# A change to a kernel

A Trainium2 kernel in Tile. Each change is traced through the code before it is run; then its result is given, and at the end why.

## The inputs

From the reference program:

~~~python
D_MODEL = 1024
BATCH = 1
SEQ = 2048
DEPTH = 1
N_META = 16
D_MIX = D_MODEL
CONV_WIDTH = D_MIX // 4
HG_WIDTH = D_MIX // 2
HG_HEAD_DIM = 128
HG_HEADS = HG_WIDTH // HG_HEAD_DIM
POOL_WIDTH = D_MIX - CONV_WIDTH - HG_WIDTH
POOL_WINDOWS = (2, 4, 8, 16)
POOL_GROUPS = len(POOL_WINDOWS)
POOL_GROUP_DIM = POOL_WIDTH // POOL_GROUPS
SHORT_CONV_K = 3
FFN_CONV_K = 3
D_FF = 2816
CHUNK = 64
D_IN = 3 * CONV_WIDTH + 4 * HG_WIDTH + POOL_WIDTH
ALPHA = (2 * DEPTH) ** 0.25
BETA = (8 * DEPTH) ** -0.25
LN_EPS = 1e-5
RMS_EPS = 1e-6
F_FLOOR = 1e-30
SPLIT_SIZES = (CONV_WIDTH,) * 3 + (HG_WIDTH,) * 4 + (POOL_WIDTH,)
SPLIT_IDX = tuple(int(s) for s in np.cumsum(SPLIT_SIZES)[:-1])
kernel_name = "hymba_conv_hgrn2_pool_deepnorm"
_first_inputs = setup_inputs
_narrow_inputs = setup_inputs
~~~

The reference program's inputs, by name, type and shape:

~~~text
x: float32 [1, 2048, 1024]
meta_tokens: float32 [16, 1024]
hg_lower_bounds: float32 [1, 512]
w_in: float32 [1, 1024, 3072]
w_conv: float32 [1, 256, 3]
w_pool: float32 [1, 4, 64, 64]
pool_scale: float32 [1, 256]
hg_norm_g: float32 [1, 128]
w_o: float32 [1, 1024, 1024]
ln1_g: float32 [1, 1024]
ln1_b: float32 [1, 1024]
w_up: float32 [1, 1024, 5632]
w_ffn_conv: float32 [1, 5632, 3]
b_ffn_conv: float32 [1, 5632]
w_down: float32 [1, 2816, 1024]
ln2_g: float32 [1, 1024]
ln2_b: float32 [1, 1024]
~~~

## The kernel

This version passes the check below.

~~~python
import math
from collections import deque
from contextlib import ExitStack
import concourse.bass as bass
import concourse.tile as tile
from concourse import mybir
from concourse.masks import make_identity
F32 = mybir.dt.float32
F32R = mybir.dt.float32r
U32 = mybir.dt.uint32
AF = mybir.ActivationFunctionType
ALU = mybir.AluOpType
PSUM = bass.MemoryType.PSUM
DRAM = bass.MemoryType.DRAM
P = 128
D = 1024
KT = D // P
SEQ = 2048
NM = 16
TOT = SEQ + NM
NB = 4
TB = SEQ // NB
TT = TB // P
WC = NM + TB
FF = 2816
FT = FF // P
NH = 4
HG = NH * P
T_CB, T_CC, T_CV, T_Q, T_F, T_PV = 0, 2, 4, 6, 10, 14
POOL_WINDOWS = (2, 4, 8, 16)
LEVELS = (2, 4, 8, 16, 32, 64)
ALPHA = 2.0 ** 0.25
LN_EPS = 1e-5
RMS_EPS = 1e-6
F_FLOOR = 1e-30
WORK = 9
AHEAD = 1000
BEHIND = 300
PACE = 1.1
def bcast_rows(row, n):
    return bass.AP(row.tensor, row.offset, [[0, n], row.ap[-1]])
class Common:
    def __init__(self, ctx, tc):
        self.tc, self.nc = tc, tc.nc
        nc = self.nc
        self.const = ctx.enter_context(tc.tile_pool(name="const", bufs=1))
        self.act = ctx.enter_context(tc.tile_pool(name="act", bufs=1))
        self.wpool = ctx.enter_context(tc.tile_pool(name="w", bufs=3))
        self.rows = ctx.enter_context(tc.tile_pool(name="rows", bufs=5))
        self.small = ctx.enter_context(tc.tile_pool(name="small", bufs=2))
        self.ps = ctx.enter_context(tc.tile_pool(name="ps", bufs=8, space=PSUM))
        self.ident = self.const.tile([P, P], F32, name="ident")
        make_identity(nc, self.ident)
        self.eps = self.const.tile([P, 2], F32, name="eps")
        nc.vector.memset(self.eps[:, 0:1], LN_EPS)
        nc.vector.memset(self.eps[:, 1:2], RMS_EPS)
        self.xT_hi = [self.act.tile([P, WC], F32R, name=f"xhi{k}") for k in range(KT)]
        self.xT_lo = [self.act.tile([P, WC], F32R, name=f"xlo{k}") for k in range(KT)]
        self.cat_hi = [self.act.tile([P, WC], F32R, name=f"chi{k}") for k in range(KT)]
        self.cat_lo = [self.act.tile([P, WC], F32R, name=f"clo{k}") for k in range(KT)]
    def bank(self):
        return self.ps.tile([P, 512], F32, tag="bank", name="bank")
    def row_tile(self):
        return self.rows.tile([P, D], F32, tag="row", name="row")
    def split(self, hi, lo, src):
        self.nc.scalar.copy(hi, src)
        self.nc.vector.tensor_sub(lo, src, hi.bitcast(F32))
    def mm3(self, out, a_hi, a_lo, b_hi, b_lo, first, last):
        mm = self.nc.tensor.matmul
        mm(out, lhsT=a_hi, rhs=b_hi, start=first, stop=False)
        mm(out, lhsT=a_hi, rhs=b_lo, start=False, stop=False)
        mm(out, lhsT=a_lo, rhs=b_hi, start=False, stop=last)
    def load_unit(self, src):
        with self.tc.high_priority(offset=AHEAD):
            raw = self.wpool.tile([P, 1024], F32, tag="w_raw", name="w_raw")
            self.nc.sync.dma_start(raw, src)
        for g in range(2):
            with self.tc.high_priority(offset=AHEAD):
                hi = self.wpool.tile([P, 512], F32R, tag="w_hi", name="w_hi")
                lo = self.wpool.tile([P, 512], F32R, tag="w_lo", name="w_lo")
                self.split(hi, lo, raw[:, g * 512:(g + 1) * 512])
            yield g, hi, lo
    def cols_proj(self, unit, pieces):
        banks = [self.bank() for _ in pieces]
        for g, hi, lo in self.load_unit(unit):
            for (c, n), u in zip(pieces, banks):
                for k in range(4 * g, 4 * g + 4):
                    kc = slice((k % 4) * P, (k % 4 + 1) * P)
                    self.mm3(u[:, 0:n], hi[:, kc], lo[:, kc], self.xT_hi[k][:, c:c + n],
                             self.xT_lo[k][:, c:c + n], k == 0, k == KT - 1)
            yield
        return [(u, c, n) for (c, n), u in zip(pieces, banks)]
    def rows_proj(self, a_hi, a_lo, units, tiles, fill=None):
        banks = [self.bank() for _ in tiles]
        kt = len(a_hi)
        if fill:
            next(fill)
        for kk in range(kt // 2):
            for g, hi, lo in self.load_unit(units[kk]):
                k = 2 * kk + g
                if fill:
                    next(fill, None)
                for (c, n), u in zip(tiles, banks):
                    self.mm3(u[0:n], a_hi[k][:, c:c + n], a_lo[k][:, c:c + n], hi, lo, k == 0, k == kt - 1)
                yield
        return [(u, c, n) for (c, n), u in zip(tiles, banks)]
    def take_columns(self, src, first):
        for k in range(KT):
            if k % 2 == 0:
                raw = self.row_tile().rearrange("p (k c) -> p k c", k=2)
                self.nc.scalar.dma_start(raw, src[:, k:k + 2, :])
            if k == 0 and first is not None:
                early = self.small.tile([P, KT * NM], F32, tag="early", name="early", bufs=1)
                self.nc.scalar.dma_start(early, first)
            self.split(self.xT_hi[k][:, NM:], self.xT_lo[k][:, NM:], raw[:, k % 2, :])
            if first is not None:
                self.split(self.xT_hi[k][:, 0:NM], self.xT_lo[k][:, 0:NM], early[:, k * NM:(k + 1) * NM])
            yield
    def transpose_rows(self, src, t0, n, c0):
        nc = self.nc
        r = min(n, P)
        for k in range(KT):
            if k % 2 == 0:
                xs = self.row_tile().rearrange("p (t c) -> p t c", t=TT)
                nc.scalar.dma_start(
                    xs[0:r, 0:n // r, :], src[t0:t0 + n, k * P:(k + 2) * P].rearrange("(t p) c -> p t c", p=r))
            pt = self.bank()
            for t in range(n // r):
                nc.tensor.transpose(
                    pt[:, t * r:(t + 1) * r], xs[0:r, t, (k % 2) * P:(k % 2 + 1) * P], self.ident[0:r, 0:r])
            self.split(self.xT_hi[k][:, c0:c0 + n], self.xT_lo[k][:, c0:c0 + n], pt[:, 0:n])
            yield
    def load_norm(self, g, b):
        self.g_sb = self.const.tile([P, D], F32, tag="ln_g", name="ln_g")
        self.nc.gpsimd.dma_start(self.g_sb, bcast_rows(g, P))
        self.b_sb = self.const.tile([P, D], F32, tag="ln_b", name="ln_b")
        self.nc.gpsimd.dma_start(self.b_sb, bcast_rows(b, P))
    def layer_norm(self, tiles, n):
        with self.tc.high_priority(offset=-BEHIND):
            self.norm_rows(tiles, n)
    def norm_rows(self, tiles, n):
        nc = self.nc
        mv = self.small.tile([P, TT, 2], F32, tag="ln_mv", name="ln_mv")
        for t, r in enumerate(tiles):
            st = self.small.tile([P, 2, 6], F32, tag="ln_st", name="ln_st")
            for h in range(2):
                nc.vector.bn_stats(st[:n, h, :], r[:n, h * 512:(h + 1) * 512])
            nc.vector.bn_aggr(mv[:n, t, :], st[:n])
        rs = self.small.tile([P, TT], F32, tag="ln_rs", name="ln_rs")
        nc.scalar.activation(rs[:n, :len(tiles)], mv[:n, :len(tiles), 1], AF.Sqrt, bias=self.eps[:n, 0:1])
        nc.vector.reciprocal(rs[:n, :len(tiles)], rs[:n, :len(tiles)])
        for t, r in enumerate(tiles):
            nc.vector.scalar_tensor_tensor(r[:n], in0=r[:n], scalar=mv[:n, t, 0:1], in1=self.g_sb[:n],
                                           op0=ALU.subtract, op1=ALU.mult)
            nc.vector.scalar_tensor_tensor(r[:n], in0=r[:n], scalar=rs[:n, t:t + 1], in1=self.b_sb[:n],
                                           op0=ALU.mult, op1=ALU.add)
class Mixers:
    def __init__(self, ctx, cm, lower, w_feat, w_rows, w_conv, w_pool, pool_scale, norm_g, w_o, x, xT, meta,
                 metaT, ln1, x1):
        self.cm, self.nc = cm, cm.nc
        nc, tc = cm.nc, cm.tc
        self.x, self.xT, self.meta, self.metaT, self.ln1, self.x1 = x, xT, meta, metaT, ln1, x1
        self.key_eng = nc.gpsimd
        self.pooled = []
        self.w_feat, self.w_rows, self.w_o = w_feat, w_rows, w_o
        cpool = ctx.enter_context(tc.tile_pool(name="m_const", bufs=1))
        self.ipool = ctx.enter_context(tc.tile_pool(name="m_i", bufs=5))
        self.hpool = ctx.enter_context(tc.tile_pool(name="m_h", bufs=1))
        self.ng = cpool.tile([P, P], F32, name="ng")
        nc.gpsimd.dma_start(self.ng, bcast_rows(norm_g, P))
        self.ctaps = cpool.tile([P, 2, 3], F32, name="ctaps")
        nc.gpsimd.dma_start(self.ctaps, w_conv.rearrange("(j p) k -> p j k", p=P))
        self.pscale = cpool.tile([P, 2], F32, name="pscale")
        nc.gpsimd.dma_start(self.pscale, pool_scale.rearrange("o (j p) -> p (o j)", p=P))
        self.wp = cpool.tile([P, 2, P], F32, name="wp")
        nc.vector.memset(self.wp, 0.0)
        for m in range(2):
            for h in range(2):
                nc.gpsimd.dma_start(self.wp[h * 64:(h + 1) * 64, m, h * 64:(h + 1) * 64], w_pool[2 * m + h])
        self.lower_bounds(cpool, lower)
        self.level_masks(cpool)
        self.cnt = cpool.tile([P, 2, NM], F32, name="cnt")
        for m in range(2):
            nc.gpsimd.iota(self.cnt[:, m, :], pattern=[[1, NM]], base=1, channel_multiplier=0,
                           allow_small_or_imprecise_dtypes=True)
            for h in range(2):
                hs = slice(h * 64, (h + 1) * 64)
                nc.vector.tensor_scalar_min(self.cnt[hs, m, :], self.cnt[hs, m, :],
                                            float(POOL_WINDOWS[2 * m + h]))
        nc.vector.reciprocal(self.cnt, self.cnt)
        self.a_buf = [cpool.tile([P, TT, P], F32, name=f"a{i}") for i in range(2)]
        self.a_meta = cpool.tile([NM, NM], F32, name="a_meta")
        for t in self.a_buf + [self.a_meta]:
            nc.vector.memset(t, 0.0)
        self.inv = cpool.tile([P, WC], F32, name="inv")
        nc.vector.memset(self.inv, 1.0)
        self.state = [cpool.tile([P, P], F32, name=f"state{h}") for h in range(NH)]
        self.chalo = [cpool.tile([P, 2], F32, name=f"chalo{m}") for m in range(2)]
        self.phalo = [cpool.tile([P, NM], F32, name=f"phalo{m}") for m in range(2)]
    def lower_bounds(self, pool, lower):
        nc = self.nc
        depth = lower.shape[0]
        z = pool.tile([P, NH, depth], F32, name="lb_z")
        for l in range(depth):
            nc.gpsimd.dma_start(z[:, :, l], lower[l:l + 1, :].rearrange("o (h p) -> p (o h)", p=P))
        m = pool.tile([P, NH], F32, name="lb_m")
        nc.vector.tensor_reduce(m, z, axis=mybir.AxisListType.X, op=ALU.max)
        for l in range(depth):
            nc.vector.tensor_sub(z[:, :, l], z[:, :, l], m)
        nc.scalar.activation(z, z, AF.Exp)
        nc.vector.tensor_reduce(m, z, axis=mybir.AxisListType.X, op=ALU.add)
        nc.vector.reciprocal(m, m)
        p0 = pool.tile([P, NH], F32, name="lb_p0")
        nc.vector.tensor_mul(p0, z[:, :, 0], m)
        self.lb = pool.tile([P, NH], F32, name="lb")
        nc.vector.tensor_sub(self.lb, p0, p0)
        self.oml = pool.tile([P, NH], F32, name="oml")
        nc.vector.tensor_scalar(self.oml, self.lb, -1.0, 1.0, op0=ALU.mult, op1=ALU.add)
        self.noml = pool.tile([P, NH], F32, name="noml")
        nc.vector.tensor_scalar(self.noml, self.oml, -1.0, None, op0=ALU.mult)
    def level_masks(self, pool):
        nc = self.nc
        self.masks = {}
        for h in (1, 2, 4, 8, 16):
            mk = pool.tile([P, P], F32, name=f"mask{h}")
            nc.gpsimd.memset(mk, 1.0)
            a = P // (2 * h)
            if h > 1:
                v = mk.rearrange("p (a u s) -> p a u s", u=2, s=h)
                nc.gpsimd.memset(v[:, :, 0, :], 0.0)
                t, pat = v[:, :, 1, :], [[1, a], [0, h]]
                tests = [(ALU.is_ge, 0, -2 * h, 1), (ALU.is_gt, h, 2 * h, -1)]
                for op, base, step, sign in tests:
                    nc.gpsimd.affine_select(out=t, in_=t, compare_op=op, fill=0.0, base=base,
                                            pattern=[[step, a], [0, h]], channel_multiplier=sign)
            else:
                v = mk.rearrange("p (a u) -> p a u", u=2)
                tests = [(0, ALU.is_equal, 0, -2, 1), (1, ALU.is_ge, 0, -2, 1), (1, ALU.is_ge, 1, 2, -1)]
                for u, op, base, step, sign in tests:
                    nc.gpsimd.affine_select(out=v[:, :, u], in_=v[:, :, u], compare_op=op, fill=0.0, base=base,
                                            pattern=[[step, a]], channel_multiplier=sign)
            self.masks[h] = mk.bitcast(U32)
    def row_tiles(self, b):
        return ([(0, NM)] if b == 0 else []) + [(NM + t * P, P) for t in range(TT)]
    def col_pieces(self, b):
        return [(0, WC // 2), (WC // 2, WC // 2)] if b == 0 else [(NM, TB)]
    def span(self, b):
        return slice(0 if b == 0 else NM, WC)
    def cols(self, b, i):
        return self.cm.cols_proj(self.w_feat[i], self.col_pieces(b))
    def values(self, b, fill):
        vals = []
        for u, c, n in (yield from self.cm.rows_proj(self.cm.xT_hi, self.cm.xT_lo, self.w_rows[0],
                                                     self.row_tiles(b), fill)):
            t = self.ipool.tile([P, HG], F32, tag="val", name="val")
            self.nc.scalar.copy(t[0:n], u[0:n])
            vals.append(t)
        return vals
    def gates(self, b, gates):
        for u, c, n in (yield from self.cm.rows_proj(self.cm.xT_hi, self.cm.xT_lo, self.w_rows[1],
                                                     self.row_tiles(b))):
            t = self.ipool.tile([P, HG], F32, tag="gate", name="gate")
            self.nc.scalar.activation(t[0:n], u[0:n], AF.Sigmoid)
            self.nc.vector.tensor_mul(t[0:n], t[0:n], u[0:n])
            tv = t.rearrange("p (h e) -> p h e", h=NH)
            self.nc.gpsimd.tensor_mul(tv[0:n], tv[0:n], self.ng[0:n].unsqueeze(1).to_broadcast([n, NH, P]))
            gates.append(t)
    def wide(self, tag, bufs):
        return self.hpool.tile([P, WC], F32, tag=tag, name=tag, bufs=bufs)
    def head_inputs(self, b, h):
        nc, s = self.nc, self.span(b)
        sig = self.wide("work", WORK)
        for u, c, n in (yield from self.cols(b, T_F + h)):
            nc.scalar.activation(sig[:, c:c + n], u[:, 0:n], AF.Sigmoid)
        pre = self.wide("pre", 2)
        nc.vector.tensor_scalar(pre[:, s], sig[:, s], self.oml[:, h:h + 1], self.lb[:, h:h + 1],
                                op0=ALU.mult, op1=ALU.add)
        nc.vector.tensor_scalar_max(pre[:, s], pre[:, s], F_FLOOR)
        k = self.wide("k", 2)
        nc.vector.tensor_scalar(k[:, s], sig[:, s], 1.0, self.noml[:, h:h + 1], op0=ALU.subtract, op1=ALU.mult)
        q = self.wide("q", 2)
        for u, c, n in (yield from self.cols(b, T_Q + h)):
            nc.scalar.mul(q[:, c:c + n], u[:, 0:n], P ** -0.5)
        return q, k, pre
    def head(self, b, h, q, k, pre, vals, gates, sums, outs):
        nc, cm, s, bank = self.nc, self.cm, self.span(b), self.cm.bank
        mm = nc.tensor.matmul
        def runs(t, w, sl):
            return t[:, sl].rearrange("p (a u s) -> p a u s", u=2, s=w)
        post = self.wide("work", WORK)
        prep, postp, invp = (runs(t, 1, s) for t in (pre, post, self.inv))
        nc.gpsimd.memset(postp[:, :, 1, :], 1.0)
        nc.scalar.copy(postp[:, :, 0, :], prep[:, :, 1, :])
        nc.vector.reciprocal(invp[:, :, 0, :], prep[:, :, 1, :])
        kB, qB = self.wide("work", WORK), self.wide("work", WORK)
        self.key_eng.tensor_mul(kB[:, s], k[:, s], post[:, s])
        nc.vector.tensor_mul(qB[:, s], q[:, s], self.inv[:, s])
        nc.vector.tensor_mul(prep[:, :, 1, :], prep[:, :, 1, :], prep[:, :, 0, :])
        yield 2
        A, Am = self.a_buf[h % 2], self.a_meta
        main = [NM + t * P for t in range(TT)]
        def level(w, ka, qa):
            pt = bank()
            for t, c in enumerate(main):
                mm(pt[:, t * P:(t + 1) * P], lhsT=ka[:, c:c + P], rhs=qa[:, c:c + P], start=True, stop=True)
            nc.vector.copy_predicated(A, self.masks[w].unsqueeze(1).to_broadcast([P, TT, P]),
                                      pt.rearrange("p (t c) -> p t c", t=TT))
            if b == 0 and w < NM:
                pm = bank()
                mm(pm[0:NM, 0:NM], lhsT=ka[:, 0:NM], rhs=qa[:, 0:NM], start=True, stop=True)
                nc.vector.copy_predicated(Am, self.masks[w][0:NM, 0:NM], pm[0:NM, 0:NM])
        def level_wide(w, M):
            pt = bank()
            starts = range(0, P, 2 * w)
            for t, c in enumerate(main):
                for o in starts:
                    mm(pt[o:o + w, t * P + o + w:t * P + o + 2 * w],
                       lhsT=M[:, c + o:c + o + w], rhs=M[:, c + o + w:c + o + 2 * w], start=True, stop=True)
            ptv = pt.rearrange("p (t c) -> p t c", t=TT)
            for o in starts:
                nc.vector.tensor_copy(A[o:o + w, :, o + w:o + 2 * w], ptv[o:o + w, :, o + w:o + 2 * w])
        level(1, kB, qB)
        for w in LEVELS:
            sl = slice(0 if b == 0 and w < NM else NM, WC)
            M = self.wide("work", WORK)
            Mv, kv, qv, prev, postv = (runs(t, w, sl) for t in (M, k, q, pre, post))
            end = [P, prev.shape[1], w]
            self.key_eng.tensor_mul(Mv[:, :, 0, :], kv[:, :, 0, :], postv[:, :, 0, :])
            self.key_eng.tensor_mul(postv[:, :, 0, :], postv[:, :, 0, :],
                                    prev[:, :, 1, w - 1:w].to_broadcast(end))
            nc.vector.tensor_mul(Mv[:, :, 1, :], qv[:, :, 1, :], prev[:, :, 1, :])
            nc.vector.tensor_mul(prev[:, :, 1, :], prev[:, :, 1, :], prev[:, :, 0, w - 1:w].to_broadcast(end))
            yield 1
            if w < 32:
                level(w, M, M)
            else:
                level_wide(w, M)
        qG, kG = self.wide("work", WORK), self.wide("work", WORK)
        self.key_eng.tensor_mul(kG[:, s], k[:, s], post[:, s])
        nc.vector.tensor_mul(qG[:, NM:], q[:, NM:], pre[:, NM:])
        yield 1
        hc = slice(h * P, (h + 1) * P)
        state = self.state[h]
        ogm = None
        if b == 0:
            pm = bank()
            nc.tensor.transpose(pm[0:NM, 0:P], kG[:, 0:NM], cm.ident)
            km = self.hpool.tile([P, P], F32, tag="km", name="km")
            nc.scalar.copy(km[0:NM], pm[0:NM, 0:P])
        pt = bank()
        for t, c in enumerate(main):
            nc.tensor.transpose(pt[:, t * P:(t + 1) * P], kG[:, c:c + P], cm.ident)
        kT = self.hpool.tile([P, TT * P], F32, tag="kT", name="kT")
        nc.scalar.copy(kT, pt)
        yield 1
        if b == 0:
            pm = bank()
            mm(pm[:, 0:P], lhsT=km[0:NM], rhs=vals[0][0:NM, hc], start=True, stop=True)
            nc.vector.tensor_copy(state, pm[:, 0:P])
        vt = [v[:, hc] for v in vals[-TT:]]
        pk = bank()
        for t in range(TT):
            mm(pk[:, t * P:(t + 1) * P], lhsT=kT[:, t * P:(t + 1) * P], rhs=vt[t], start=True, stop=True)
        st = self.hpool.tile([P, TT, P], F32, tag="st", name="st")
        nc.scalar.copy(st[:, 0, :], state)
        for t in range(TT):
            nc.vector.scalar_tensor_tensor(
                st[:, t + 1, :] if t + 1 < TT else state, in0=st[:, t, :],
                scalar=pre[:, main[t] + P - 1:main[t] + P], in1=pk[:, t * P:(t + 1) * P],
                op0=ALU.mult, op1=ALU.add)
        yield 1
        gt = [g[:, hc] for g in gates[-TT:]]
        assert len(gt) == TT
        if b == 0:
            pm = bank()
            mm(pm[0:NM, 0:P], lhsT=Am, rhs=vals[0][0:NM, hc], start=True, stop=True)
            ogm = self.hpool.tile([P, P], F32, tag="ogm", name="ogm", bufs=NH)
            sq = self.hpool.tile([P, P], F32, tag="sq", name="sq")
            nc.scalar.activation(sq[0:NM], pm[0:NM, 0:P], AF.Square, accum_out=sums[0:NM, h, TT:TT + 1])
            nc.vector.tensor_mul(ogm[0:NM], pm[0:NM, 0:P], gates[0][0:NM, hc])
        po = bank()
        for t, c in enumerate(main):
            ot = po[:, t * P:(t + 1) * P]
            mm(ot, lhsT=qG[:, c:c + P], rhs=st[:, t, :], start=True, stop=False)
            mm(ot, lhsT=A[:, t, :], rhs=vt[t], start=False, stop=True)
        og = self.hpool.tile([P, TT, P], F32, tag="og", name="og", bufs=NH)
        for t in range(TT):
            sq = self.hpool.tile([P, P], F32, tag="sq", name="sq")
            nc.scalar.activation(sq, po[:, t * P:(t + 1) * P], AF.Square, accum_out=sums[:, h, t:t + 1])
            nc.vector.tensor_mul(og[:, t, :], po[:, t * P:(t + 1) * P], gt[t])
        outs.append((og, ogm))
    def finish(self, b, outs, sums):
        nc, cm = self.nc, self.cm
        rs = self.hpool.tile([P, NH, TT + 1], F32, tag="rs", name="rs", bufs=2)
        nc.scalar.activation(rs, sums, AF.Sqrt, scale=1.0 / P, bias=cm.eps[:, 1:2])
        nc.vector.reciprocal(rs, rs)
        yield 4
        for h, (og, ogm) in enumerate(outs):
            hi, lo = cm.cat_hi[2 + h], cm.cat_lo[2 + h]
            nc.vector.tensor_mul(og, og, rs[:, h, 0:TT].unsqueeze(2).to_broadcast([P, TT, P]))
            pt = cm.bank()
            for t in range(TT):
                nc.tensor.transpose(pt[:, t * P:(t + 1) * P], og[:, t, :], cm.ident)
            cm.split(hi[:, NM:], lo[:, NM:], pt)
            if b == 0:
                nc.vector.tensor_scalar(ogm[0:NM], ogm[0:NM], rs[0:NM, h, TT:TT + 1], None, op0=ALU.mult)
                pm = cm.bank()
                nc.tensor.transpose(pm[:, 0:NM], ogm[0:NM], cm.ident[0:NM, 0:NM])
                cm.split(hi[:, 0:NM], lo[:, 0:NM], pm[:, 0:NM])
            yield 1
    def conv_tile(self, b, m):
        nc, cm, s = self.nc, self.cm, self.span(b)
        taps, halo = self.ctaps, self.chalo[m]
        cc = self.wide("cp", 4)
        for u, c, n in (yield from self.cols(b, T_CC + m)):
            nc.scalar.copy(cc[:, c:c + n], u[:, 0:n])
        for u, c, n in (yield from self.cols(b, T_CV + m)):
            nc.vector.tensor_mul(cc[:, c:c + n], cc[:, c:c + n], u[:, 0:n])
        y = self.wide("cp", 4)
        nc.scalar.mul(y[:, s], cc[:, s], taps[:, m, 2:3])
        for d in (1, 2):
            nc.vector.scalar_tensor_tensor(
                y[:, s.start + d:], in0=cc[:, s.start:WC - d], scalar=taps[:, m, 2 - d:3 - d],
                in1=y[:, s.start + d:], op0=ALU.mult, op1=ALU.add)
        if b > 0:
            nc.vector.scalar_tensor_tensor(y[:, NM:NM + 1], in0=halo[:, 1:2], scalar=taps[:, m, 1:2],
                                           in1=y[:, NM:NM + 1], op0=ALU.mult, op1=ALU.add)
            nc.vector.scalar_tensor_tensor(y[:, NM:NM + 2], in0=halo, scalar=taps[:, m, 0:1],
                                           in1=y[:, NM:NM + 2], op0=ALU.mult, op1=ALU.add)
        nc.gpsimd.tensor_copy(halo, cc[:, WC - 2:WC])
        for u, c, n in (yield from self.cols(b, T_CB + m)):
            nc.vector.tensor_mul(y[:, c:c + n], y[:, c:c + n], u[:, 0:n])
        cm.split(cm.cat_hi[m][:, s], cm.cat_lo[m][:, s], y[:, s])
    def pool_tile(self, b, m):
        nc, cm, s = self.nc, self.cm, self.span(b)
        H, W = NM, NM + WC
        def buf(name):
            return self.hpool.tile([P, W], F32, tag="cp", name=name, bufs=4)
        v = buf("pv")
        if b == 0:
            nc.gpsimd.memset(v[:, 0:H], 0.0)
            start = 0
        else:
            nc.gpsimd.tensor_copy(v[:, H:2 * H], self.phalo[m])
            start = H
        for u, c, n in (yield from self.cols(b, T_PV + m)):
            nc.scalar.copy(v[:, H + c:H + c + n], u[:, 0:n])
        nc.gpsimd.tensor_copy(self.phalo[m], v[:, W - H:W])
        d = buf("pd")
        prev, width = v, 1
        for gi, win in enumerate(POOL_WINDOWS[:2 * m + 2]):
            start += width
            hs = slice(0 if gi <= 2 * m else 64, P)
            cur = buf("pw")
            nc.gpsimd.tensor_add(cur[hs, start:W], prev[hs, start:W], prev[hs, start - width:W - width])
            if gi >= 2 * m:
                r = slice((gi - 2 * m) * 64, (gi - 2 * m + 1) * 64)
                nc.vector.scalar_tensor_tensor(
                    d[r, s], in0=cur[r, H + s.start:W], scalar=1.0 / win, in1=v[r, H + s.start:W],
                    op0=ALU.mult, op1=ALU.subtract)
                if b == 0:
                    nc.vector.tensor_mul(d[r, 0:NM], cur[r, H:H + NM], self.cnt[r, m, :])
                    nc.vector.tensor_sub(d[r, 0:NM], d[r, 0:NM], v[r, H:H + NM])
            prev, width = cur, win
        self.pooled.append((b, m, d))
    def pool_maps(self):
        nc, cm = self.nc, self.cm
        for b, m, d in self.pooled:
            for c, n in self.col_pieces(b):
                u = cm.bank()
                nc.tensor.matmul(u[:, 0:n], lhsT=self.wp[:, m, :], rhs=d[:, c:c + n], start=True, stop=True)
                hi = cm.cat_hi[6 + m][:, c:c + n]
                nc.scalar.mul(hi, u[:, 0:n], self.pscale[:, m:m + 1])
                nc.vector.scalar_tensor_tensor(
                    cm.cat_lo[6 + m][:, c:c + n], in0=u[:, 0:n], scalar=self.pscale[:, m:m + 1],
                    in1=hi.bitcast(F32), op0=ALU.mult, op1=ALU.subtract)
        self.pooled.clear()
    def out_proj(self, b, half, res):
        nc, cm = self.nc, self.cm
        tiles = self.row_tiles(b)
        if half == 0:
            for c, n in tiles:
                r = cm.row_tile()
                t0 = b * TB + c - NM
                nc.scalar.dma_start(r[0:n], self.meta if n == NM else self.x[t0:t0 + n, :])
                res.append(r)
        nn = slice(half * 512, (half + 1) * 512)
        prod = yield from cm.rows_proj(cm.cat_hi, cm.cat_lo, self.w_o[half], tiles)
        for (u, c, n), r in zip(prod, res):
            nc.vector.scalar_tensor_tensor(r[0:n, nn], in0=r[0:n, nn], scalar=ALPHA, in1=u[0:n],
                                           op0=ALU.mult, op1=ALU.add)
        if half == 1:
            if b == 0:
                cm.layer_norm(res[:1], NM)
            cm.layer_norm(res[-TT:], P)
            for (c, n), r in zip(tiles, res):
                nc.scalar.dma_start(self.x1[b * TB + c:b * TB + c + n, :], r[0:n])
    def run(self, pending):
        cm = self.cm
        for b in range(NB):
            fill = cm.take_columns(self.xT[b], self.metaT if b == 0 else None)
            sums = self.hpool.tile([P, NH, TT + 1], F32, tag="sums", name="sums", bufs=2)
            self.nc.gpsimd.memset(sums, 1.0)
            outs, gates, res = [], [], []
            vals = yield from self.values(b, fill)
            self.pool_maps()
            for h in range(NH):
                q, k, pre = yield from self.head_inputs(b, h)
                pending.append(self.head(b, h, q, k, pre, vals, gates, sums, outs))
                if h == 0:
                    if b == 0:
                        cm.load_norm(*self.ln1)
                    yield from self.gates(b, gates)
                if h == 1 and b > 0:
                    yield from self.out_proj(b - 1, 0, res)
                if h == 2 and b > 0:
                    yield from self.out_proj(b - 1, 1, res)
            pending.append(self.finish(b, outs, sums))
            yield from self.conv_tile(b, 0)
            yield from self.conv_tile(b, 1)
            yield from self.pool_tile(b, 0)
            yield from self.pool_tile(b, 1)
    def run_last(self):
        res = []
        for half in range(2):
            yield from self.out_proj(NB - 1, half, res)
class Ffn:
    def __init__(self, ctx, cm, x1, w_up, w_conv, b_conv, w_down, out):
        self.cm, self.nc = cm, cm.nc
        nc, tc = cm.nc, cm.tc
        self.x1, self.out = x1, out
        self.w_up, self.w_dn = w_up, w_down
        pool = ctx.enter_context(tc.tile_pool(name="f_const", bufs=1, reuse_waits="tile"))
        self.ypool = ctx.enter_context(tc.tile_pool(name="f_y", bufs=4, reuse_waits="tile"))
        self.taps = pool.tile([P, 2 * FT, 3], F32, name="f_taps")
        nc.gpsimd.dma_start(self.taps, w_conv.rearrange("(j p) k -> p j k", p=P))
        self.bias = pool.tile([P, 2 * FT], F32, name="f_bias")
        nc.gpsimd.dma_start(self.bias, b_conv.rearrange("o (j p) -> p (o j)", p=P))
        self.halo = pool.tile([P, 2 * FT, 2], F32, name="f_halo")
        own = FT - KT
        self.hi = [pool.tile([P, TB], F32R, name=f"ahi{j}") for j in range(own)]
        self.lo = [pool.tile([P, TB], F32R, name=f"alo{j}") for j in range(own)]
        self.hi += [t[:, 0:TB] for t in cm.cat_hi]
        self.lo += [t[:, 0:TB] for t in cm.cat_lo]
    def tap(self, y, u, j, i):
        self.nc.vector.scalar_tensor_tensor(y, in0=u, scalar=self.taps[:, j, i:i + 1], in1=y,
                                            op0=ALU.mult, op1=ALU.add)
    def newest(self, y, u, j):
        self.nc.scalar.activation(y, u, AF.Identity, bias=self.bias[:, j:j + 1], scale=self.taps[:, j, 2:3])
    def conv(self, y, u, j, prev):
        n = y.shape[1]
        self.newest(y, u, j)
        self.tap(y[:, 1:n], u[:, 0:n - 1], j, 1)
        self.tap(y[:, 2:n], u[:, 0:n - 2], j, 0)
        self.tap(y[:, 0:1], prev[:, 1:2], j, 1)
        self.tap(y[:, 0:2], prev, j, 0)
    def up_tile(self, b, j):
        cm = self.cm
        h = TB // 2
        pieces = [(NM - 2, h + 2), (NM + h, h)] if b == 0 else [(NM, TB)]
        y = self.ypool.tile([P, TB], F32, tag="y", name="y")
        halo = self.halo[:, j, :]
        prod = yield from cm.cols_proj(self.w_up[j], pieces)
        if b == 0:
            ua, ub = prod[0][0], prod[1][0]
            self.newest(y[:, 0:h], ua[:, 2:h + 2], j)
            self.tap(y[:, 0:h], ua[:, 1:h + 1], j, 1)
            self.tap(y[:, 0:h], ua[:, 0:h], j, 0)
            self.conv(y[:, h:], ub[:, 0:h], j, ua[:, h:h + 2])
            self.nc.vector.tensor_copy(halo, ub[:, h - 2:h])
        else:
            u = prod[0][0]
            self.conv(y, u, j, halo)
            if b < NB - 1:
                self.nc.vector.tensor_copy(halo, u[:, TB - 2:TB])
        return y
    def up(self, b):
        for j in range(FT):
            yg = yield from self.up_tile(b, j)
            self.nc.scalar.activation(yg, yg, AF.Silu)
            yv = yield from self.up_tile(b, FT + j)
            self.nc.vector.tensor_mul(yv, yg, yv)
            self.cm.split(self.hi[j], self.lo[j], yv)
    def down(self, b):
        nc, cm = self.nc, self.cm
        t0 = b * TB
        res = []
        for t in range(TT):
            r = cm.row_tile()
            nc.scalar.dma_start(r, self.x1[NM + t0 + t * P:NM + t0 + (t + 1) * P, :])
            res.append(r)
        groups = [(0, range(TT)), (1, range(TT))] if b + 1 < NB else \
            [(0, range(TT)), (1, range(0, TT // 2)), (1, range(TT // 2, TT))]
        for half, rows in groups:
            nn = slice(half * 512, (half + 1) * 512)
            prod = yield from cm.rows_proj(self.hi, self.lo, self.w_dn[half], [(t * P, P) for t in rows])
            for t, (u, c, n) in zip(rows, prod):
                nc.vector.scalar_tensor_tensor(res[t][:, nn], in0=res[t][:, nn], scalar=ALPHA, in1=u,
                                               op0=ALU.mult, op1=ALU.add)
            if half == 1:
                cm.layer_norm([res[t] for t in rows], P)
                for t in rows:
                    nc.scalar.dma_start(self.out[t0 + t * P:t0 + (t + 1) * P, :], res[t])
def load_tokens(cm, x1, b):
    if b == 0:
        yield from cm.transpose_rows(x1, NM - 2, 2, NM - 2)
    yield from cm.transpose_rows(x1, NM + b * TB, TB, NM)
def drive(main, pending):
    credit = 0.0
    for _ in main:
        credit = credit + PACE if pending else 0.0
        while pending and credit > 0:
            try:
                credit -= next(pending[0])
            except StopIteration:
                pending.popleft()
def finish_all(pending):
    for g in pending:
        for _ in g:
            pass
    pending.clear()
def hybrid_layer_kernel(tc, x, xT, meta_tokens, metaT, hg_lower_bounds, w_feat, w_rows, w_conv, w_pool, pool_scale,
                        hg_norm_g, w_o, ln1_g, ln1_b, w_up, w_ffn_conv, b_ffn_conv, w_down, ln2_g, ln2_b, out):
    nc = tc.nc
    with ExitStack() as ctx:
        dpool = ctx.enter_context(tc.tile_pool(name="dram", bufs=1, space=DRAM))
        x1 = dpool.tile([TOT, D], F32, name="x1")
        ctx.enter_context(tc.manual_schedule(engines={nc.tensor.engine}))
        cm = Common(ctx, tc)
        pending = deque()
        with ExitStack() as mctx:
            mix = Mixers(mctx, cm, hg_lower_bounds, w_feat, w_rows, w_conv[0], w_pool[0], pool_scale, hg_norm_g,
                         w_o, x[0], xT, meta_tokens, metaT, (ln1_g, ln1_b), x1)
            drive(mix.run(pending), pending)
            drive(load_tokens(cm, x1, 0), pending)
            finish_all(pending)
            mix.pool_maps()
        ffn = Ffn(ctx, cm, x1, w_up, w_ffn_conv[0], b_ffn_conv, w_down, out[0])
        drive(mix.run_last(), pending)
        cm.load_norm(ln2_g, ln2_b)
        for b in range(NB):
            drive(ffn.up(b), pending)
            if b + 1 < NB:
                drive(load_tokens(cm, x1, b + 1), pending)
            drive(ffn.down(b), pending)
_OUTS = [((1, SEQ, D), 'float32')]
def lay_out(x, meta_tokens, hg_lower_bounds, w_in, w_conv, w_pool, pool_scale, hg_norm_g, w_o, ln1_g, ln1_b,
            w_up, w_ffn_conv, b_ffn_conv, w_down, ln2_g, ln2_b):
    def cols(w, tiles):
        return w.reshape(KT, P, tiles, P).transpose(2, 1, 0, 3).reshape(tiles, P, KT * P)
    def rows(w):
        return w.reshape(-1, 2, P, w.shape[1] // 512, 512).transpose(3, 0, 2, 1, 4).reshape(
            w.shape[1] // 512, -1, P, 1024)
    w = w_in[0]
    feat = cols(w, w.shape[1] // P)
    return {
        'x': x, 'xT': x[0].reshape(NB, TB, KT, P).transpose(0, 3, 2, 1),
        'meta_tokens': meta_tokens, 'metaT': meta_tokens.reshape(NM, KT, P).transpose(2, 1, 0).reshape(P, KT * NM),
        'hg_lower_bounds': hg_lower_bounds,
        'w_feat': feat[list(range(14)) + [22, 23]], 'w_rows': rows(w[:, 1792:2816]),
        'w_conv': w_conv, 'w_pool': w_pool, 'pool_scale': pool_scale, 'hg_norm_g': hg_norm_g,
        'w_o': rows(w_o[0]), 'ln1_g': ln1_g, 'ln1_b': ln1_b, 'w_up': cols(w_up[0], 2 * FT),
        'w_ffn_conv': w_ffn_conv, 'b_ffn_conv': b_ffn_conv, 'w_down': rows(w_down[0]),
        'ln2_g': ln2_g, 'ln2_b': ln2_b,
    }
def kernel(**inputs):
    import numpy as np
    import concourse.bacc as bacc
    from concourse.bass_utils import run_bass_kernel_spmd
    nc = bacc.Bacc("TRN2", target_bir_lowering=False, num_devices=1)
    arrays, args = {}, []
    for name, a in lay_out(**{n: np.asarray(v) for n, v in inputs.items()}).items():
        a = np.ascontiguousarray(a)
        arrays[f"in_{name}_dram"] = a
        args.append(nc.dram_tensor(f"in_{name}_dram", a.shape, mybir.dt.from_np(a.dtype), kind="ExternalInput").ap())
    for i, (shape, dtype) in enumerate(_OUTS):
        dt = mybir.dt.from_np(np.dtype(dtype))
        args.append(nc.dram_tensor(f"out_{i}_dram", shape, dt, kind="ExternalOutput").ap())
    with tile.TileContext(nc) as tc:
        hybrid_layer_kernel(tc, *args)
    r = run_bass_kernel_spmd(nc, [arrays], core_ids=[0])
    got = tuple(r.results[0][f"out_{i}_dram"] for i in range(len(_OUTS)))
    return got[0]
~~~

## The check

Each version is built for the chip and then run in the instruction-level simulator with its race detector on. The run must end, and the outputs must be finite and agree with the reference within bounds. A version can fail by a data race, a semaphore race, a deadlock, NaN or inf, wrong values, a read of memory that it has not written, or a refusal by the build. The simulator fills memory that was never written with NaN and refuses most reads of bytes that still belong to an earlier tile. Tile gives a tile its slot at its first write; tiles of one tag take their slots in the order in which the code first writes them, while other ready work may be reordered; a deadlock over slots is found when the kernel is built. The race detector takes semaphore waits and drains, with what follows from them, as order. Queue order serves between TensorE's matmuls and transposes, except in the row-tile case below; on another engine it does not order a compute instruction's write after an earlier compute instruction's read, whatever the distance. It also counts as data races, when nothing orders them, two engines on one PSUM bank and 32-partition quadrant, reads included; two matmuls from different row tiles of one tiling mode into one bank and quadrant; and two Pool instructions in which different Q7 cores both read or both write the same 16 partitions, the cores being counted from each operand's start partition. A wait on an engine's compute instruction covers its earlier compute instructions. Most reads of SBUF or PSUM bytes last written under another tensor's name are refused, padding included.

## Change 1, to the kernel above

~~~diff
--- before.py
+++ after.py
@@ -503,7 +503,6 @@
             self.nc.gpsimd.memset(sums, 1.0)
             outs, gates, res = [], [], []
             vals = yield from self.values(b, fill)
-            self.pool_maps()
             for h in range(NH):
                 q, k, pre = yield from self.head_inputs(b, h)
                 pending.append(self.head(b, h, q, k, pre, vals, gates, sums, outs))
@@ -516,10 +515,11 @@
                 if h == 2 and b > 0:
                     yield from self.out_proj(b - 1, 1, res)
             pending.append(self.finish(b, outs, sums))
+            yield from self.pool_tile(b, 0)
+            yield from self.pool_tile(b, 1)
             yield from self.conv_tile(b, 0)
             yield from self.conv_tile(b, 1)
-            yield from self.pool_tile(b, 0)
-            yield from self.pool_tile(b, 1)
+            self.pool_maps()
     def run_last(self):
         res = []
         for half in range(2):
@@ -634,7 +634,6 @@
             drive(mix.run(pending), pending)
             drive(load_tokens(cm, x1, 0), pending)
             finish_all(pending)
-            mix.pool_maps()
         ffn = Ffn(ctx, cm, x1, w_up, w_ffn_conv[0], b_ffn_conv, w_down, out[0])
         drive(mix.run_last(), pending)
         cm.load_norm(ln2_g, ln2_b)
~~~

### Trace

1. The diff, hunk by hunk.
- Hunk 1 removes `self.pool_maps()` after `values(b, fill)`. It touches `d` (tag `cp`), tag `bank`, and `cat_hi/lo[6+m]`.
- Hunk 2 puts `pool_tile(b,0/1)` before `conv_tile(b,0/1)` and calls `pool_maps()` at the end of each block. It touches the order of tag `cp` tiles (bufs=4) and the writes of `cat[0,1,6,7]`.
- Hunk 3 removes the last `mix.pool_maps()` after `finish_all`.

2. Tag `cp` has 4 slots. The new allocation order in one block is:
- pool 0: v0, d0, pwA, pwB (windows 2 and 4).
- pool 1: v1, d1, four pw tiles.
- conv 0: cc0, y0.
- conv 1: cc1, y1.

`d0` and `d1` stay live until `pool_maps`, now after both conv tiles. The question is whether the live count ever exceeds 4.

3. Pool 0, in first-write order. v0 is written by the memset or halo copy, pwA by `tensor_add` at gi=0, d0 by `scalar_tensor_tensor` at gi=0 (since gi >= 0), then pwB at gi=1. The live set is v0, pwA, d0, pwB, which is 4. Afterwards only d0 is held.

4. Pool 1, with d0 held.
- v1 brings the count to 2, and pw1 (gi=0) to 3.
- pw2 reads pw1, which makes 4.
- pw3 needs a slot, and pw1 is free once pw2 is written, so the count stays 4.
- d1 is first written at gi=2 with d0, v1, pw3 live and pw2 released after the pw3 add. The count is 4.
- pw4 (gi=3) reads pw3, and the following d1 write reads v1. The live set is d0, v1, d1, pw3, and pw4 would be a fifth.

5. The passing code runs pool 0 then pool 1 in the same order with `pool_maps` later, so the count of five must be resolved. The slot for pw4 can come only from d0, whose last reader is the `pool_maps` matmul `rhs=d[:, c:c + n]`. v1 and d1 are still used after pw4, and pw3 is its input.

In the passing version that matmul is written after `values(b+1)`. It needs `wp`, d0 and a bank, and nothing ahead of it on TensorE depends on pw4. So pw4 on GpSimd waits until the m=0 matmul has run in the next block. Then d0 frees, pw4 and d1 complete, and the m=1 matmul follows. The passing code works only because no `cp` tile is written between pw4 and the release of d0.

6. In the new order, cc0, y0, cc1 and y1 come between pw4 and `pool_maps`. Tiles of one tag are first written in the order the code writes them, so `nc.scalar.copy(cc[:, c:c + n], u[:, 0:n])` for cc0 cannot precede pw4. Once d1 is written no slot is free either, since d0, v1, d1 and pw3 hold all four until d0 is released. So cc0 waits on the release of d0, and so on the pool matmul for m=0.

7. The question is whether that matmul can run ahead of the conv matmuls. The kernel enters `tc.manual_schedule(engines={nc.tensor.engine})`. Its definition is not printed, and the name together with the hand pacing in `drive` points to TensorE keeping the written order. The Trainium skill, "TensorE: Matmul & The Clock Gate", states that matmuls start and end in program order once queued. The pool matmul is written after six `cols_proj` calls.

8. Banks held by those six calls, none of which can be evacuated.
- T_CC+0 waits for cc0's slot.
- T_CV+0 multiplies into cc0.
- T_CB+0 multiplies into y0, which needs cc0 and a slot.
- The same holds for m=1.

For b=0, `col_pieces` gives two pieces of 264 columns, so each call takes 2 banks and six calls need 12. The pool `ps` has bufs=8. After T_CC+0, T_CV+0, T_CB+0 and T_CC+1, all 8 banks are held. T_CV+1 needs a ninth bank.

For b=1 to 3 each call takes one bank, which makes 6 held plus 1 for the pool matmul. That could fit within 8, but block 0 comes first.

9. The cycle at b=0 runs as follows. The T_CV+1 matmul waits for a bank. Banks free only through cc0 or cc1 writes. Those wait for a `cp` slot, which frees only when the pool matmul reads d0. That matmul also needs a tile of tag `bank`, and bank tiles are first written in code order, so its bank comes after the twelve conv banks. The cycle therefore closes by the tag-order rule alone, whatever `manual_schedule` does. Any transposes from the pending `finish` that are interleaved there only take more banks.

10. The remaining places.
- `cat[6,7]` of block b is now written at the end of block b. `out_proj(b-1)` read the previous contents at h=1 and h=2 of block b, and `out_proj(b)` reads the new contents in block b+1, or for block 3 in `run_last`, so the data order is right.
- Removing the last call loses nothing, because block 3 calls `pool_maps` inside `run`.
- `phalo` and `chalo` are independent of each other, so the swap leaves them intact.
- No new operands or engines appear.

11. The values would be correct if the program could be scheduled. The cycle over `cp` slots and PSUM banks in block 0 holds on every schedule and arises before any data is produced. The build is expected to find it as a deadlock over slots.

Verdict before the run: it deadlocks (chance of passing: 6 in 100).

### Result

The version deadlocked.

~~~text
DeadlockException: Deadlock detected!
Tile sums_4297 (needed by I-4298, InstMemset from kernel.py::503) is waiting for a slot of tag 'sums' (without tag= or offset=, a tile's tag is its name) of pool 'm_h' (bufs=2); all of that tag's slots are held by sums_204, sums_2212.
Tile ln_g_8517 (needed by I-8518, InstDMACopy from kernel.py::135) is waiting for a slot of tag 'ln_g' (without tag= or offset=, a tile's tag is its name) of pool 'const' (bufs=1); all of that tag's slots are held by ln_g_554.
Tile ln_b_8519 (needed by I-8520, InstDMACopy from kernel.py::137) is waiting for a slot of tag 'ln_b' (without tag= or offset=, a tile's tag is its name) of pool 'const' (bufs=1); all of that tag's slots are held by ln_b_556.
Tile row_2991 (needed by I-2992, InstDMACopy from kernel.py::485) is waiting for a slot of tag 'row' (without tag= or offset=, a tile's tag is its name) of pool 'rows' (bufs=5); all of that tag's slots are held by row_2218, row_2260, row_2327, row_2388, row_2989.
Tile pw_1620 (needed by I-1621, InstTensorTensor from kernel.py::455) is waiting for a slot of tag 'cp' of pool 'm_h' (bufs=4); all of that tag's slots are held by pd_1520, pd_1610, pv_1531, pw_1615.
Tile work_2282 (needed by I-2283, InstTensorTensor from kernel.py::328) is waiting for a slot of tag 'work' (without tag= or offset=, a tile's tag is its name) of pool 'm_h' (bufs=9); all of that tag's slots are held by work_1890, work_1891, work_2012, work_2016, work_2017, work_2092, work_2145, work_2187, work_2251.
Tile bank_1931 (needed by I-1932, InstMatmult from kernel.py::347) is waiting for a slot of tag 'bank' (without tag= or offset=, a tile's tag is its name) of pool 'ps' (bufs=8); all of that tag's slots are held by bank_1626, bank_1627, bank_1716, bank_1717, bank_1808, bank_1809, bank_1899, bank_1900.
[cut]
~~~

## Trying a fix

Steps 5 to 9 found this fault: `pw_1620` is pw4, and `pd_1520`, `pd_1610`, `pv_1531`, `pw_1615` are d0, d1, v1, pw3 in tag `cp`. The eight `bank` holders match step 8. The d0 matmul must precede the conv projections, so `pool_maps` moves there.

~~~diff
--- before.py
+++ after.py
@@ -518,7 +518,7 @@
             yield from self.pool_tile(b, 0)
             yield from self.pool_tile(b, 1)
+            self.pool_maps()
             yield from self.conv_tile(b, 0)
             yield from self.conv_tile(b, 1)
-            self.pool_maps()
     def run_last(self):
         res = []
~~~

The m=0 matmul now needs only d0, `wp` and a bank, with no conv bank ahead of it. It frees d0, pw4 takes that slot, and d1 follows. Block 0 asks for four banks here, and all drain through `cat[6]` and `cat[7]`. The remaining risk is the changed interleaving of the last head with the pool tiles, including new predecessors in the `cp` slots. No `cp` tile comes between pw4 and the maps, as in the passing version, so success is likely. Chance of passing: 87 in 100.

The patched version passed the check.

The pass confirms that calling `pool_maps` before the conv tiles cures the deadlock; the patched version was not run on a chip. Of the change, only the call at the block's end is given up, and with it the chance to write conv projections ahead of the pool matmuls. The try's "must precede the conv projections" is too strong: by count, a fifth `cp` slot would let pw4 proceed, though its space was not tested.

## Why change 1 failed

Rule, from the check's description: a tile takes its slot at its first write, and tiles of one tag are first written in code order. By the trace's count, a slot is free again only after its tile's last reader.

Before the change pw4 waited for d0 too. What protected it was that the banks written between pw4 and those of `pool_maps`, those of `values` among them, drain without a `cp` slot that comes after pw4's.

On a chip. The build stops while the instructions are being ordered, so no program exists and nothing reaches a chip.

The trace in hindsight. Steps 4, 5, 8 and 9 decided it: the `cp` holders and the four pairs of banks in the message are those that they count.

Steps 8 and 9 name the wrong ninth bank: "The T_CV+1 matmul waits for a bank". The listed waiter is needed by an InstMatmult at line 347. Counted from the `head` multiply at line 328, that is likely `nc.tensor.transpose(pm[0:NM, 0:P], kG[:, 0:NM], cm.ident)` of a pending head; step 9 mentioned only `finish`. The cycle is unchanged.

Step 9's "Banks free only through cc0 or cc1 writes" leaves out y0, into which T_CB+0 is multiplied; y0 is blocked in the same way.

Step 5's "only because no `cp` tile is written" omits a second condition: the banks ahead of `pool_maps` have to drain, at least enough of them to leave it one, without a `cp` slot that comes after pw4's. Its "written after `values(b+1)`" does not hold for block 3, whose maps were called after `load_tokens` and `finish_all`.

Step 7 guessed at the unprinted `manual_schedule`; step 9 removed that dependence. Step 8's doubt about b=1 to 3 under the failing order stays open. The patched version passed with those blocks in its own order.

To carry over. When a reorder moves the last reader of a pooled tile later, count the live tiles of that tag against `bufs` at each first write. Where a tile waits for that reader, check that the PSUM banks written before the reader's own bank can drain, at least enough of them to leave it one, without a slot of that tag that comes after the waiting tile's.
